# A change to a kernel

A Trainium2 kernel in raw Bass. Each change is traced through the code before it is run; then its result is given, and at the end why.

## The inputs

From the reference program:

~~~python
D_MODEL = 1024
BATCH = 1
SEQ = 256
DEPTH = 2
CTX_LEN = 256
GRID_W = 64
HEAD_DIM = 64
BRANCH_WIDTH = 512
N_BRANCH = 3
CONV_WIDTH = BRANCH_WIDTH
CONV_K = 3
NA_HEADS = BRANCH_WIDTH // HEAD_DIM
NA_WIDTH = NA_HEADS * HEAD_DIM
NA_ROWS_MAX = 8
NA_COLS = 16
NA_QCOL_BLOCK = 16
NA_KCOL_BLOCK = 32
SW_Q_HEADS = BRANCH_WIDTH // HEAD_DIM
SW_KV_HEADS = 2
SW_Q_WIDTH = SW_Q_HEADS * HEAD_DIM
SW_KV_WIDTH = SW_KV_HEADS * HEAD_DIM
SW_WINDOW = 128
SW_BLOCK = 128
ROPE_BASE = 10000.0
ROPE_AXIS_FREQS = HEAD_DIM // 4
N_EXPERTS = 16
EXPERT_FF = 1024
CAPACITY_FACTOR = 2
RMS_EPS = 1e-6
NEG = -1e30
IN_SPLITS = [CONV_WIDTH] * 3 + [NA_WIDTH] * 3 + [SW_Q_WIDTH, SW_KV_WIDTH, SW_KV_WIDTH] + [D_MODEL] * N_BRANCH
IN_WIDTH = 3 * CONV_WIDTH + 3 * NA_WIDTH + SW_Q_WIDTH + 2 * SW_KV_WIDTH + N_BRANCH * D_MODEL
kernel_name = 'hybrid_dit_conv_natten_swa_ec_moe'
_drawn_inputs = setup_inputs
def setup_inputs(seed: int = 0) -> dict:
    key = jax.random.key(seed)
    ks = jax.random.split(key, 19)
    D = D_MODEL
    def nrm(k, shape, scale):
        return jax.random.normal(k, shape, jnp.float32) * scale
    return {
        'x': nrm(ks[0], (BATCH, SEQ, D), 1.0),
        'c': nrm(ks[1], (BATCH, D), 1.0),
        'ctx': nrm(ks[2], (BATCH, CTX_LEN, D), 1.0),
        'c_ctx': nrm(ks[3], (D,), 1.0),
        'w_ada': nrm(ks[4], (DEPTH, D, 6 * D), 0.5 * D ** -0.5),
        'b_ada': nrm(ks[5], (DEPTH, 6 * D), 0.02),
        'g_mix': 1.0 + nrm(ks[6], (DEPTH, D), 0.02),
        'w_in': nrm(ks[7], (DEPTH, D, IN_WIDTH), D ** -0.5),
        'conv_w': nrm(ks[8], (DEPTH, CONV_K, CONV_WIDTH), CONV_K ** -0.5),
        'na_rpb': nrm(ks[9], (DEPTH, NA_HEADS, 2 * NA_ROWS_MAX - 1, 2 * NA_COLS - 1), 0.1),
        'sw_sink': nrm(ks[10], (DEPTH, SW_Q_HEADS), 0.5),
        'w_branch': nrm(ks[11], (DEPTH, N_BRANCH, BRANCH_WIDTH, D), BRANCH_WIDTH ** -0.5),
        'w_out': nrm(ks[12], (DEPTH, D, D), D ** -0.5),
        'g_ffn': 1.0 + nrm(ks[13], (DEPTH, D), 0.02),
        'w_router': nrm(ks[14], (DEPTH, D, N_EXPERTS), D ** -0.5),
        'w_exp_gate': nrm(ks[15], (DEPTH, N_EXPERTS, D, EXPERT_FF), D ** -0.5),
        'w_exp_up': nrm(ks[16], (DEPTH, N_EXPERTS, D, EXPERT_FF), D ** -0.5),
        'w_exp_down': nrm(ks[17], (DEPTH, N_EXPERTS, EXPERT_FF, D), EXPERT_FF ** -0.5),
        'g_final': 1.0 + nrm(ks[18], (D,), 0.02),
    }
def setup_inputs(seed=0):
    import zlib
    import numpy as np
    out = dict(_drawn_inputs(seed))
    spreads = {}
    factors = {'g_mix': 4.159, 'na_rpb': 45.019, 'sw_sink': 8.0, 'g_ffn': 5.275, 'g_final': 8.302}
    for name, (base, spread) in spreads.items():
        noise = np.random.default_rng([zlib.crc32(name.encode()), seed]).standard_normal(out[name].shape)
        drawn = base * np.exp(spread * noise) if base else spread * noise
        out[name] = __import__('jax').numpy.asarray(drawn.astype(out[name].dtype))
    for name, factor in factors.items():
        out[name] = (out[name] * factor).astype(out[name].dtype)
    return out
~~~

## The kernel

This version passes the check below. Parts that the changes do not touch are left out, as marked.

~~~python
from contextlib import ExitStack
import numpy as np
import concourse.bass as bass
from concourse import mybir
D = 1024
SEQ = 256
CTX = 256
TOK = SEQ + CTX
DEPTH = 2
GRID_W = 64
HD = 64
BW = 512
NE = 16
# ... lines 14 to 17 left out
NTT = TOK // 128
# ... lines 19 to 22 left out
SLOT = 4096
# ... lines 24 to 34 left out
NBLK = 3
# ... lines 36 to 81 left out
        self.at = at
        self.b = b
        self.bank = bank
        self.before = before
# ... lines 86 to 102 left out
        self.half = half
# ... lines 104 to 121 left out
        self.ns = ns
# ... lines 123 to 148 left out
        self.tiles = tiles
# ... lines 150 to 158 left out
class Plan:
# ... lines 160 to 162 left out
        self.tiles = self.turn = self.act = self.dve = 0
# ... lines 164 to 174 left out
        self.sums = 0
# ... lines 176 to 185 left out
    def tile(self, act=False, dve=False, bank=None, counted=True):
# ... lines 187 to 189 left out
        if own:
            bank = self.turn % NBLK
# ... lines 192 to 213 left out
        before = [free] if free else [c for a, b, c in self.occupants if a < hi and lo < b]
# ... lines 215 to 235 left out
def make_plan():
# ... lines 237 to 292 left out
    def ada(l, c, loaded=None, buffer=0):
        def go():
            halves = loaded or [P.load([(0, (4, 512), ("w_ada", l, 512 * c, 512, 4 * r, 4))]) for r in range(2)]
            v, half = c // 2, c % 2
            mm = P.tile(dve=True)
# ... lines 298 to 309 left out
    def window_ada(l, c, pieces):
        mm = P.tile(act=True)
# ... lines 312 to 318 left out
    for l in range(DEPTH):
        P.layer = l
        last = l == DEPTH - 1
# ... lines 322 to 532 left out
        for p in range(KB):
# ... lines 534 to 537 left out
            sums = dpair(0, p)
# ... lines 539 to 541 left out
        for p in range(KB):
            nxt, atoms = qk("sw", p + 1) if p + 1 < KB else (None, [])
            sums = dpair(1, p)
            if last:
                mid = len(sums) // 2
                now = ((4,), (5, 6), (7,), (8,))[p]
                sums = sums[:mid] + [("call", ada(l, now[0]))] + sums[mid:] + [("call", ada(l, c)) for c in now[1:]]
# ... lines 549 to 604 left out
        ns = 1 if last else 2
# ... lines 606 to 660 left out
        lt, at = P.tile(dve=True), P.tile(dve=True, bank=3)
# ... lines 662 to 720 left out
def hybrid_dit_kernel(nc, A, out):
# ... lines 722 to 728 left out
    with ctx:
# ... lines 730 to 738 left out
        def sb(name, shape, at, dt=f32):
            return nc.alloc_sbuf_tensor_at(name, shape, dt, offset=at)
        R_X = region(16384)
        R_RING = region(NRING * 16384)
        R_HT = R_RING + 6 * 16384
        R_WS = region(8192 * NWS)
        R_MRG = region(16384)
        R_PT = region(12288)
        R_P = region(4096)
        R_BIAS = region(2048)
        R_GT = region(2048)
        R_QT = region(2048)
        R_VSW = region(2048)
        X = sb("X", [128, NTT, D], R_X)
# ... lines 753 to 780 left out
        FT = [sb(f"FT{i}", [128, TOK], R_P + 2048 * i) for i in range(2)]
# ... lines 782 to 788 left out
        XN = sb("XN", [128, NTT, D], R_MRG)
# ... lines 790 to 792 left out
        SQA = sb("SQA", [128, 512], R_BIAS)
# ... lines 794 to 811 left out
        STB = [sb(f"STB{i}", [128, SEQ], R_GT + 1024 * i) for i in range(2)]
        YE = sb("YE", [128, 512], R_WS + 18432)
        GF = sb("GF", [128, D], R_RING + 4 * SLOT)
        CONST = sb("CONST", [128, sum(CONST_W)], region(4 * sum(CONST_W)))
        at = [sum(CONST_W[:i]) for i in range(len(CONST_W) + 1)]
        IDENT = CONST[:, at[0]:at[1]]
# ... lines 818 to 835 left out
        SM = sb("SM", [128, 176], region(704))
        SS, VV, SD, RS, NW = (SM[:, 4 * i:4 * i + 4] for i in range(5))
# ... lines 838 to 848 left out
        SSP = SM[:, 112:128].rearrange("p (t i) -> p t i", i=4)
# ... lines 850 to 854 left out
        BANK = [ctx.enter_context(nc.psum_tensor(f"bank{i}", [128, 512], f32)) for i in range(8)]
        BLK, SB_, TB, PVB = BANK, BANK[3:5], BANK[5:7], BANK[7]
        GAB, UAB, XGB, HTB, YAB, SCB = BANK[0], BANK[1], BANK[2:4], BANK[4], BANK[5], BANK[6:8]
        LGB, LATE = BANK[7], BANK[4:7]
        def sem(name):
            return ctx.enter_context(nc.semaphore(name))
# ... lines 861 to 927 left out
        stb_ready = sem("stb_ready")
        sc_ready = sem("sc_ready")
        x_added = sem("x_added")
        gf_in = sem("gf_in")
        gained = sem("gained")
        out_scaled = [sem(f"out_scaled{t}") for t in range(2)]
        dve_chain = sem("dve_chain")
        act_chain = sem("act_chain")
        zeroed = sem("zeroed")
        sem_named = {"dve_evicted": dve_evicted, "qk_ready": qk_ready, "mrg_ready": mrg_ready, "ht_ready": ht_ready, "pv_ready": pv_ready}
        w_in = [sem(f"w_in{j}") for j in range(NWIN)]
        expert_in = [sem(f"expert_in{j}") for j in range(max(NSL))]
        tail_in = [sem(f"tail_in{j}") for j in range(8)]
        chunk_used = sem("chunk_used")
        half_used = sem("half_used")
        NS = [2] * (DEPTH - 1) + [1]
        ADDS = [4 * n for n in NS]
        ADD0 = [NE * sum(ADDS[:l]) for l in range(DEPTH + 1)]
        def slot_pieces(l, i):
            j = ORDER[l][i]
            if j < NRING:
                return [ring[:, SLOT * j:SLOT * j + SLOT].rearrange("p (k n) -> p k n", k=4)]
            if j == NRING + 2:
                return [turned_rows[:], CONST[:, at[1]:at[1] + D].rearrange("p (k n) -> p k n", k=1)]
# ... lines 952 to 956 left out
            return ORDER[l][c % NSL[l]] == NRING + 1 and c + NSL[l] < NCH - 2
        def expert_row(l, c, k):
            pieces = slot_pieces(l, c % NSL[l])
            piece, r = [(piece, r) for piece in pieces for r in range(piece.shape[1])][k]
            return piece[:, r, :]
# ... lines 962 to 967 stand in the diff
        def released(t):
            return (dve_evicted, t.dve) if t.dve else (act_evicted, t.act)
        def source(ref):
            name, i, c0, n = ref[:4]
            a = A[name]
            if name == "w_branch":
                a = a.rearrange("l b k n -> (l b) k n")
            rows = slice(128 * ref[4], 128 * (ref[4] + ref[5])) if len(ref) > 4 else slice(None)
# ... lines 976 to 990 left out
        def x_tile(d, ntt):
            return X[:, 0:ntt, 128 * d:128 * d + 128]
        def bcast_rows(row):
            return bass.AP(tensor=row.tensor, offset=row.offset, ap=[[0, 128]] + list(row.ap))
        NCONST, NLATE = 10, DEPTH + 2
        block = ctx.enter_context(nc.Block())
        @block.sync
        def _(sp):
            sp.dma_start(IDENT, A["consts"][:, 0:128]).then_inc(const_in, 16)
            def load_expert(l, c, halves=None):
# ... lines 1001 to 1008 left out
                for i, to in enumerate(pieces):
# ... lines 1010 to 1013 left out
            for l in range(DEPTH + 1):
                for s in P.steps[l]:
                    if s.kind == "load":
# ... lines 1017 to 1020 left out
                        if s.chunk is P.chunks[1]:
                            sp.dma_start(X[:, 0:2, :], A["x"].rearrange("o (t p) d -> p (o t) d", p=128)).then_inc(x_in, 16)
                            sp.dma_start(X[:, 2:4, :], A["ctx"].rearrange("o (t p) d -> p (o t) d", p=128)).then_inc(ctx_in, 16)
# ... lines 1024 to 1029 left out
                    elif s.kind == "gt2_bias":
                        sp.wait_ge(pv_ready, s.sets)
                        G = 2 * (s.l + 1)
                        rows, cols = 128 // G, D // G
# ... lines 1034 to 1051 left out
                    elif s.kind == "final":
                        sp.wait_ge(chunk_used, last_in_slot(DEPTH - 1, ORDER[DEPTH - 1].index(1)))
                        sp.dma_start(GF[:], bcast_rows(A["g_final"])).then_inc(gf_in, 16)
                        sp.wait_ge(out_scaled[0], 1)
                        sp.dma_start(out[0, 0:128, :], XN[:, 0, :]).then_inc(out_written, 16)
                        sp.wait_ge(out_written, 32)
        @block.gpsimd
        def _(pool):
# ... lines 1060 to 1068 left out
            pool.wait_ge(rpb_in, 16 * DEPTH)
# ... lines 1070 to 1075 left out
            pool.wait_ge(rpb_saved, 16 * DEPTH)
            for l in range(DEPTH):
                for s in P.steps[l]:
                    if s.kind == "bias":
# ... lines 1080 to 1082 left out
                        if l > waited_layer:
                            waited_layer = l
                            pool.wait_ge(x_added, ADD0[l])
# ... lines 1086 to 1126 left out
        def _(act):
            chain = [0]
            norms = [0]
            def link(ins):
                chain[0] += 1
                ins.then_inc(act_chain, 1)
                act.wait_ge(act_chain, chain[0])
            def norm(s):
                nc.scalar.activation(PRIME[:, 15 + norms[0]:16 + norms[0]], IDENT[:, 0:1], ACT.Sqrt)
                for i in range(s.ntt):
                    tt = i
                    if s.layer == DEPTH:
                        act.wait_ge(x_added, ADD0[DEPTH])
                    elif s.layer > 0:
                        tt = 2 * (i % 2) + i // 2
                        act.wait_ge(x_added, ADD0[s.layer] - ADDS[s.layer - 1] + 2 * (i + 1))
# ... lines 1143 to 1166 left out
            for l in range(DEPTH + 1):
                for s in P.steps[l]:
# ... lines 1169 to 1173 left out
                    elif kind == "split":
# ... lines 1175 to 1178 left out
                        elif s.layer and b.buffer == NWS - 1 and b.out == "ac" and b.i == NWS - 1:
                            act.wait_ge(x_added, ADD0[s.layer])
# ... lines 1181 to 1186 left out
                    elif kind == "presquare":
# ... lines 1188 to 1190 left out
                        for tt in range(s.ntt):
                            if s.d == 0:
                                part, junk = X[:, tt, 0:512], SQA[:]
                            else:
                                part, junk = X[:, tt, 512:768], SQA[:, 0:256]
# ... lines 1196 to 1200 left out
                    elif kind == "xt":
                        act.wait_ge(blk_ready, s.tile.ready)
                        nc.scalar.copy(XT[l][:, s.d, 0:SEQ * s.ns], BLK[s.tile.bank][:, 0:SEQ * s.ns]).then_inc(act_evicted, 1)
# ... lines 1204 to 1213 left out
                    elif kind == "done":
# ... lines 1215 to 1220 left out
                        elif b.out == "v":
                            if l == 0 and b.i == 1:
                                act.wait_ge(rpb_tiled, DEPTH)
# ... lines 1224 to 1280 left out
                    elif kind == "route":
# ... lines 1282 to 1286 left out
                        nc.scalar.activation(PRIME[:, 10 + l:11 + l], IDENT[:, 0:1], ACT.Exp)
                        act.wait_ge(dve_evicted, s.lt.dve)
                        nc.scalar.activation(AFF[:, :, 0:s.ns, :], AFF[:, :, 0:s.ns, :], ACT.Exp).then_inc(aff_exp, 1)
                        def late_bank(i):
                            a = s.early[i]
                            act.wait_ge(blk_ready, a.tile.ready)
                            nc.scalar.copy(MBW[l][i % 2][:], BLK[a.tile.bank][:]).then_inc(act_evicted, 1)
                        late_bank(0)
                        act.wait_ge(rs_ready, norms[0])
                        for tt in range(s.ns, s.ntt):
                            last = nc.scalar.activation(XN[:, tt, :], X[:, tt, :], ACT.Copy, scale=RS[:, tt:tt + 1])
# ... lines 1298 to 1302 left out
                    elif kind == "moe":
                        G = 2 if s.ns == 2 else 4
                        tw, nw = 128 // G, D // G
                        def keep(n):
                            for b in range(s.ns):
                                act.wait_ge(gathered, XG0[l] + s.ns * n + b + 1)
                                nc.scalar.copy(XG[b][:], XGB[b][:]).then_inc(xg_ready, 1)
                        keep(0)
                        for e in range(NE):
# ... lines 1312 to 1318 left out
                            act.wait_ge(hid_turned, e0 + 1)
                            hidt = HIDT[l][e % 2][:, :, 0:tw].rearrange("p (h c) t -> p c h t" if G == 2 else "p (c h) t -> p c h t", h=G)
                            nc.scalar.activation(hidt, HTB[:, 0:8 * tw].rearrange("p (c h t) -> p c h t", h=G, t=tw), ACT.Copy,
                                                 scale=0.5).then_inc(hidt_ready, 1)
                            act.wait_ge(gates_turned, e0 + 1)
                            nc.scalar.copy(STB[e % 2][:], HTB[:, 0:SEQ]).then_inc(stb_ready, 1)
# ... lines 1325 to 1336 stand in the diff
                        act.wait_ge(rs_ready, norms[0])
                        nc.scalar.activation(XN[:, 1, :], XN[:, 1, :], ACT.Copy, scale=RS[:, 1:2]).then_inc(out_scaled[1], 1)
                        act.wait_ge(out_scaled[1], 1)
                        act.dma_start(out[0, 128:256, :], XN[:, 1, :]).then_inc(out_written, 16)
        @block.vector
        def _(dve):
            chain = [0]
            counts = dict(norm=0, route=0)
            def link(ins):
                chain[0] += 1
                ins.then_inc(dve_chain, 1)
                dve.wait_ge(dve_chain, chain[0])
# ... lines 1349 to 1352 left out
            def root(ntt):
                n = counts["norm"]
                nc.vector.tensor_scalar(VV[:, 0:ntt], SS[:, 0:ntt], 1.0 / D, EPS, ALU.mult, ALU.add).then_inc(var_ready, 1)
                dve.wait_ge(var_ready, n)
                dve.wait_ge(std_ready, n)
                link(nc.vector.reciprocal(RS[:, 0:ntt], SD[:, 0:ntt]))
                link(nc.vector.tensor_tensor(NW[:, 0:ntt], RS[:, 0:ntt], RS[:, 0:ntt], ALU.mult))
                link(nc.vector.tensor_tensor(NW[:, 0:ntt], NW[:, 0:ntt], VV[:, 0:ntt], ALU.mult))
                link(nc.vector.tensor_scalar(NW[:, 0:ntt], NW[:, 0:ntt], -0.5, 1.5, ALU.mult, ALU.add))
                nc.vector.tensor_tensor(RS[:, 0:ntt], RS[:, 0:ntt], NW[:, 0:ntt], ALU.mult).then_inc(rs_ready, 1)
                dve.wait_ge(rs_ready, n)
            def finish_modulation(s, turned, sums, reduced, natural=False):
                reduced(nc.vector.tensor_reduce(sums, turned, AX.X, ALU.add))
                m = MOD[:, s.l, s.v, 4 * s.half:4 * s.half + 4, :]
                c0, g0 = 48 * s.l + 8 * s.v + 4 * s.half, 96 + 8 * s.l + 4 * s.half
                bias, gain = COLS[:, c0:c0 + 4], COLS[:, g0:g0 + 4]
                ffn = COLS[:, C_FFN:NCOLS].rearrange("p (k r) -> p r k", r=NROW3)
                if natural:
                    m, gain = SCN[:, 4 * s.half:4 * s.half + 4, :], COLS[:, g0 + 16:g0 + 20]
                elif s.v in (SH2, SC2):
                    bias, gain = ffn[:, 4 * s.l + 2 * (s.v - SH2) + s.half, :], ffn[:, 8 + 2 * s.l + s.half, :]
                bias, gain = (v.unsqueeze(2).broadcast_to((128, 4, 2)) for v in (bias, gain))
                add = nc.vector.tensor_tensor(m, sums, bias, ALU.add)
                if s.v in (SH1, SH2):
                    add.then_inc(mod_ready, 1)
                elif s.v == GT1:
                    link(add)
                    nc.vector.tensor_scalar(m, m, 0.5, None, ALU.mult).then_inc(mod_ready, 1)
                else:
                    link(add)
                    link(nc.vector.tensor_scalar(m, m, 1.0, None, ALU.add))
                    nc.vector.tensor_tensor(m, m, gain, ALU.mult).then_inc(mod_ready, 1)
            def by_column(bank):
                return bank[:].rearrange("p (k j c) -> p k c j", k=4, j=4)[:, :, 0:2, :]
            for l in range(DEPTH + 1):
                for s in P.steps[l]:
                    kind = s.kind
                    if kind == "pre":
                        link(nc.vector.memset(CS[:], 0.0))
                        dve.wait_ge(act_evicted, s.tile.act)
                        link(nc.vector.scalar_tensor_tensor(T2, TC, 1.0, COLS[:, C_COND:C_CONV], ALU.add, ALU.mult))
                        nc.vector.tensor_scalar(CS[:, :, 0:2].rearrange("p k s -> p s k"), T2.rearrange("p (s k) -> p s k", s=2),
                                                0.5, None, ALU.mult).then_inc(cs_ready, 1)
# ... lines 1396 to 1401 left out
                    elif kind == "ada":
                        dve.wait_ge(blk_ready, s.tile.ready)
                        nc.vector.tensor_copy(MB[s.buffer][:], BLK[s.tile.bank][:]).then_inc(dve_evicted, 1)
                    elif kind == "ada2":
                        if s.v == GT2V:
# ... lines 1407 to 1409 left out
                            nc.vector.tensor_tensor(g2, BLK[s.out[0].bank][64 * s.half:64 * s.half + 64, :], g2, ALU.add).then_inc(dve_evicted, 1)
# ... lines 1411 to 1423 left out
                    elif kind == "trmod":
                        dve.wait_ge(act_evicted, s.tile.act)
                        link(nc.vector.tensor_copy(HH[:, s.k, :], FT[s.k % 2][:]))
                        nc.vector.tensor_tensor(HL[:, s.k, :], FT[s.k % 2][:], HH[:, s.k, :].bitcast(f32), ALU.subtract).then_inc(ht_ready, 1)
                    elif kind == "done":
# ... lines 1429 to 1433 left out
                        if b.out == "ax":
# ... lines 1435 to 1438 left out
                            nc.vector.tensor_tensor(U[:, b.i, 0:ns, 1:SEQ + 1], t[:, 0:b.n].rearrange("p (s t) -> p s t", s=ns),
                                                    AC[:, b.i, 0:b.n].rearrange("p (s t) -> p s t", s=ns), ALU.mult).then_inc(dve_evicted, 1)
                        elif b.out == "ab":
# ... lines 1442 to 1450 left out
                            nc.vector.tensor_tensor(ct, ct, t[:, 0:b.n].rearrange("p (s t) -> p s t", s=ns), ALU.mult).then_inc(dve_evicted, 1)
# ... lines 1452 to 1456 left out
                        elif b.out == "nq":
                            dve.wait_ge(act_evicted, b.tile.act)
                            nc.vector.scalar_tensor_tensor(QS[b.p % 2][:, 1, 0:b.n], t[:, 0:b.n], HD ** -0.5,
                                                           QS[b.p % 2][:, 0, 0:b.n].bitcast(f32), ALU.mult, ALU.subtract).then_inc(dve_evicted, 1)
# ... lines 1461 to 1463 left out
                        elif b.out == "br":
                            dve.wait_ge(act_evicted, b.gate.tile.act)
                            g, m = GT[:, 0:b.n], MRG[l][:, b.d, 0:b.n]
                            if b.i == 0:
                                nc.vector.scalar_tensor_tensor(m, g, 1.0, t[:, 0:b.n], ALU.add, ALU.mult).then_inc(dve_evicted, 1)
                            else:
                                nc.vector.scalar_tensor_tensor(g, g, 1.0, t[:, 0:b.n], ALU.add, ALU.mult).then_inc(dve_evicted, 1)
# ... lines 1471 to 1476 left out
                    elif kind == "finish":
                        b = s.blk
                        ns = b.n // SEQ
                        if b.out == "v":
                            dve.wait_ge(blk_ready, b.out_tile.ready)
                            dst = V[:, :, 128 * b.i:128 * b.i + 128] if b.i < KB else VS[:]
                            nc.vector.tensor_copy(dst, BLK[b.out_tile.bank][:].rearrange("p (t c) -> p t c", t=NTT)).then_inc(dve_evicted, 1)
# ... lines 1484 to 1491 left out
                        elif b.out == "out":
                            dve.wait_ge(blk_ready, b.out_tile.ready)
                            xs = x_tile(b.d, 2 * ns)
                            nc.vector.tensor_tensor(xs, xs, BLK[b.out_tile.bank][:, 0:b.n].rearrange("p (t c) -> p t c", t=2 * ns), ALU.add).then_inc(dve_evicted, 1)
# ... lines 1496 to 1511 left out
                    elif kind == "router_bias":
                        dve.wait_ge(blk_ready, s.tile.ready)
                        nc.vector.tensor_reduce(SUMJ[:], IDENT.rearrange("p (j r) -> p r j", j=4), AX.X, ALU.add).then_inc(summer_ready, 1)
                        nc.vector.tensor_copy(BR, BLK[s.tile.bank][:, 0:2 * NE].rearrange("p (q e) -> p q e", q=2)).then_inc(dve_evicted, 1)
                    elif kind == "score":
                        for x in s.pair:
# ... lines 1518 to 1523 left out
                            if x.qt < 2:
# ... lines 1525 to 1532 left out
                                nc.vector.tensor_reduce(NM[u2], MX[u2], AX.X, ALU.max, negate=True).then_inc(max_ready, 1)
                            elif x.br == "na":
                                if x.u >= 2:
                                    dve.wait_ge(turn_ready, x.u - 1)
                                nc.vector.tensor_reduce(NM[u2], sc[:, 0:CTX], AX.X, ALU.max, negate=True).then_inc(max_ready, 1)
                            else:
# ... lines 1539 to 1541 left out
                                nc.vector.tensor_scalar(NM[u2], MX[u2][:, 0:1], sink, -1.0, ALU.max, ALU.mult).then_inc(max_ready, 1)
                    elif kind == "normalise":
# ... lines 1544 to 1556 left out
                        nc.vector.tensor_scalar(PB[u2][:, 0:n], PB[u2][:, 0:n], RSM[u2], None, ALU.mult).then_inc(norm_ready, 1)
                    elif kind == "o_low":
# ... lines 1559 to 1561 left out
                        cols = slice(SEQ * st.grp, SEQ * st.grp + SEQ)
                        nc.vector.tensor_tensor(OL[l][ob][:, st.p, cols], PVB[:, 0:SEQ], OH[l][ob][:, st.p, cols].bitcast(f32), ALU.subtract).then_inc(o_ready, 1)
                    elif kind == "route":
# ... lines 1565 to 1572 left out
                        link(nc.vector.tensor_tensor(lt, BLK[s.lt.bank][:, 0:NE * ntt].rearrange("p (t e) -> p t e", e=NE),
                                                     RS[:, 0:ntt].unsqueeze(2).broadcast_to((128, ntt, NE)), ALU.mult))
                        lq = lt.rearrange("p (q j) e -> p q j e", j=2)
                        link(nc.vector.tensor_tensor(lq, lq, BR[:, 0:ns, :].unsqueeze(2).broadcast_to((128, ns, 2, NE)), ALU.add))
                        link(nc.vector.tensor_reduce(RMX[:, 0:ntt], lt, AX.X, ALU.max, negate=True))
# ... lines 1578 to 1583 left out
                        link(nc.vector.tensor_reduce(rs, aff, AX.X, ALU.add))
                        link(nc.vector.reciprocal(RSUM[:, 0:ntt], RSUM[:, 0:ntt]))
                        nc.vector.tensor_tensor(aff, aff, rs.unsqueeze(3).broadcast_to((128, 2, ns, NE)), ALU.mult).then_inc(aff_ready, 1)
                        R = NE * ns
                        dve.wait_ge(blk_ready, s.at.ready)
                        nc.vector.tensor_copy(WK[0:R, :], BLK[s.at.bank][0:R, 0:SEQ]).then_inc(dve_evicted, 1)
# ... lines 1590 to 1595 left out
                        nc.vector.tensor_tensor(CODE[0:R, :], CUM[0:R, :], MASK[0:R, :], ALU.mult).then_inc(code_ready, 1)
                        dve.wait_ge(blk_ready, s.code.ready)
                        nc.vector.tensor_copy(CODT[l][:, :, 0:ns, :].rearrange("p j s e -> p j (s e)"),
                                              BLK[s.code.bank][:, 0:64].rearrange("p (j r) -> p j r", j=2)[:, :, 0:R]).then_inc(dve_evicted, 1)
# ... lines 1600 to 1605 left out
                        for i, a in enumerate(s.early):
                            dve.wait_ge(late_turned, a.turned)
                            if a.v == GT2V:
                                if i == 0:
                                    dve.wait_ge(gt2_in, 32 + 64)
                                for c in range(2):
                                    rows = slice(64 * a.half + 32 * c, 64 * a.half + 32 * c + 32)
# ... lines 1613 to 1615 left out
                    elif kind == "moe":
                        G = 2 if s.ns == 2 else 4
                        tw, nw = 128 // G, D // G
                        adds, add0, xe0 = ADDS[l], ADD0[l], 2 * NPAIR * l
                        def scale(n):
                            for h in range(2):
# ... lines 1622 to 1624 left out
                                if s.ns == 2:
                                    got = XGB[h][:].rearrange("p (a e t) -> p a e t", a=8, e=2)
                                else:
                                    got = XGB[0][:].rearrange("p (a h e t) -> p h a e t", a=4, h=2, e=2)[:, h]
                                nc.vector.tensor_tensor(rows, got, sc.unsqueeze(2).unsqueeze(3).broadcast_to((128, 4 * s.ns, 2, CAP)), ALU.mult).then_inc(xe_scaled, 1)
# ... lines 1630 to 1636 stand in the diff
                            else:
                                parts = [(0, c) for c in range(4)]
                            for i, (tile, c) in enumerate(parts):
                                dve.wait_ge(sc_ready, a0 + i + 1)
                                if s.ns == 2:
                                    xs, ys = X[:, tile, 512 * c:512 * c + 512], banks[i][:]
                                else:
                                    xs, ys = X[:, 0:2, 256 * c:256 * c + 256], banks[i][:].rearrange("p (j n) -> p j n", j=2)
                                nc.vector.tensor_tensor(xs, xs, ys, ALU.add).then_inc(x_added, 1)
# ... lines 1646 to 1651 left out
                        def weigh(e):
# ... lines 1653 to 1655 left out
                            for j in range(2):
                                for q in range(s.ns):
                                    last = nc.vector.tensor_scalar(sg[:, j, :, q, :], SLOTS.unsqueeze(1).broadcast_to((128, G, CAP)), CODT[l][:, j, q, e:e + 1],
                                                                   AFF[:, j, q, e:e + 1], ALU.is_equal, ALU.mult)
# ... lines 1660 to 1663 left out
                        for e in range(NE):
# ... lines 1665 to 1668 left out
                            nc.vector.scalar_tensor_tensor(TH[l][:, 0:nw], TH[l][:, 0:nw], 1.0, GAB[:, 0:nw], ALU.add, ALU.mult).then_inc(silu_ready, 1)
# ... lines 1670 to 1674 left out
                            nc.vector.tensor_tensor(HID[l][:, 0:nw], TH[l][:, 0:nw], UAB[:, 0:nw], ALU.mult).then_inc(hid_ready, 1)
                            if e % 2 == 0 and n < NPAIR:
                                scale(n)
                                if n + 2 < NPAIR:
                                    pick(n + 2)
                        add_rows(NE - 2)
# ... lines 1681 to 1693 stand in the diff
            def open_tile(t):
                if t.before is not None:
                    sem_, v = released(t.before)
                    pe.wait_ge(sem_, v)
                return BLK[t.bank]
            def modulation(s, halves=(0, 1)):
                t = open_tile(s.tile) if 0 in halves else BLK[s.tile.bank]
                for kk in halves:
# ... lines 1702 to 1704 left out
                    for j in range(4):
                        last = mm(t[32 * j:32 * j + 32, :], CS[:, 4 * kk + j, :], w[:, j, :], start=kk == 0, stop=kk == 1,
                                  tile_position=(0, 32 * j))
# ... lines 1708 to 1710 left out
            for l in range(DEPTH):
                first_block = True
                for s in P.steps[l]:
                    kind = s.kind
                    if kind == "pre":
                        pe.wait_ge(const_in, 16 * NCONST)
                        t = open_tile(s.tile)
                        nc.tensor.transpose(t[:, 0:NROW1], ROWS[0:NROW1, 0, :], IDENT[0:NROW1, 0:NROW1])
                        nc.tensor.transpose(t[:, NROW1:C_FFN], ROWS[0:NROW2, 1, :], IDENT[0:NROW2, 0:NROW2])
                        for k in range(4):
                            last = nc.tensor.transpose(t[:, C_FFN + NROW3 * k:C_FFN + NROW3 * k + NROW3], ROWS3[:, k::4], IDENT[0:NROW3, 0:NROW3])
# ... lines 1722 to 1725 left out
                    elif kind == "xt":
                        pe.wait_ge(dve_evicted, s.blk.out_tile.dve)
                        t = open_tile(s.tile)
                        for tt in range(2 * s.ns):
                            last = nc.tensor.transpose(t[:, 128 * tt:128 * tt + 128], x_tile(s.d, 2 * s.ns)[:, tt, :], IDENT)
                        last.then_inc(blk_ready, 1)
                        xt_act = s.tile.act
                    elif kind == "logits":
# ... lines 1734 to 1737 left out
                        for j in range(4):
                            last = mm(LGB[32 * j:32 * j + 32, 0:n], WS2[:, 4 * s.d + j, :, :].rearrange("p q e -> p (q e)"), XT[l][:, 4 * s.d + j, 0:n],
                                      start=s.d == 0, stop=s.d == 1, tile_position=(0, 32 * j))
                        if s.d == 1:
                            last.then_inc(logits_ready, 1)
                    elif kind == "router_bias":
                        t = open_tile(s.tile)
                        for k in range(KD):
                            last = mm(t[:, 0:2 * NE], SLOTS[:, 0:1].broadcast_to((128, 128)), SHW[:, k, :, :].rearrange("p q e -> p (q e)"),
                                      start=k == 0, stop=k == KD - 1)
                        last.then_inc(blk_ready, 1)
                    elif kind == "ada2":
                        pe.wait_ge(dve_evicted, s.tile.dve)
                        if s.v == GT2V:
                            t = open_tile(s.out[0])
                            mm(t[:], SELB[:, 1, :], MB[s.buffer][:], start=True, stop=True).then_inc(blk_ready, 1)
                        else:
                            t = open_tile(s.out[0])
                            for k in range(4):
                                cols = slice(k, 512, 4) if s.v in (SH2, SC2) else slice(128 * k, 128 * k + 128)
# ... lines 1758 to 1794 left out
                    elif kind == "finish":
# ... lines 1796 to 1802 left out
                        elif b.out in ("sk", "sq"):
# ... lines 1804 to 1807 left out
                            mm(t[:, 0:SEQ], ROT, QT[:, 0:SEQ], start=True, stop=True).then_inc(rot_ready, 1)
                    elif kind == "score":
# ... lines 1810 to 1814 left out
                        for i, (qp, kp) in enumerate(((0, 0), (0, 1), (1, 0))):
                            for x in s.pair:
                                rows = slice(64 * x.hh, 64 * x.hh + 64)
                                k = KS[x.p % 2][rows, kp, k0:TOK] if x.br == "na" else dup[rows, kp, x.p // 2, k0:TOK]
                                last = mm(SB_[x.u % 2][:, 0:x.nk], QS[x.p % 2][rows, qp, q0:q0 + 128], k, start=i == 0, stop=i == 2,
                                          tile_position=(64 * x.hh, 0))
# ... lines 1821 to 1830 left out
                    elif kind == "pv":
# ... lines 1832 to 1836 left out
                        for c in range(n):
                            for hh in range(2):
# ... lines 1839 to 1841 left out
                                last = mm(PVB[64 * hh:64 * hh + 64, 0:SEQ], v, buf[:, hh, c, :], start=c == 0, stop=c == n - 1,
                                          tile_position=(0, 64 * hh))
                        last.then_inc(pv_ready, 1)
                    elif kind == "route":
# ... lines 1846 to 1874 left out
                        for j in range(2):
                            last = nc.tensor.transpose(t[:, 32 * j:32 * j + R], CODE[0:R, 128 * j:128 * j + 128], IDENT[0:R, 0:R])
                        last.then_inc(blk_ready, 1)
                    elif kind == "moe":
                        G = 2 if s.ns == 2 else 4
                        tw, nw = 128 // G, D // G
                        adds, add0, xg0, xe0 = ADDS[l], ADD0[l], XG0[l], 2 * NPAIR * l
                        xep = XEP[s.ns - 1]
                        def gather(n):
# ... lines 1884 to 1890 left out
                            if s.ns == 2:
                                parts = [[(XGB[h][64 * q:64 * q + 64, :], q, 2 * q, h, 64 * q) for q in range(2)] for h in range(2)]
                            else:
                                parts = [[(XGB[0][64 * h:64 * h + 64, :], 0, 0, h, 64 * h) for h in range(2)]]
                            for side in parts:
                                for j in range(2):
                                    for bank, q, tt, h, at_ in side:
                                        last = mm(bank, SELP[n % 2][:, j, q, :, :].rearrange("p e t -> p (e t)"), XN[:, tt + j, 512 * h:512 * h + 512],
                                                  start=j == 0, stop=j == 1, tile_position=(0, at_))
                                last.then_inc(gathered, 1)
                        def turn_rows(n):
                            for b in range(s.ns):
                                pe.wait_ge(xg_ready, xg0 + s.ns * n + b + 1)
                                for k in range(4):
                                    last = nc.tensor.transpose(XGB[b][:, 128 * k:128 * k + 128], XG[b][:, k::4], IDENT)
                                last.then_inc(xt_turned, 1)
                        def product(out_bank, stationary, c0, spread, rows=None, between=None):
                            for k in range(KD):
# ... lines 1909 to 1918 left out
                                for g in range(G):
                                    last = mm(out_bank[tw * g:tw * g + tw, 0:nw], stationary(k), w[:, g::G] if spread else w[:, nw * g:nw * g + nw],
                                              start=k == 0, stop=k == KD - 1, tile_position=(0, tw * g))
                                if k % 4 == 3:
                                    last.then_inc(chunk_used, 1)
                                elif k % 4 == 1 and by_halves(l, c):
                                    last.then_inc(half_used, 1)
                                if between:
                                    between(k)
                        def scatter(e, first, n):
                            e0, a0, banks = NE * l + e, add0 + adds * e, scatter_banks(e, s.ns)
# ... lines 1930 to 1935 stand in the diff
                                if s.ns == 2:
                                    j, q, c = i // 4, i // 2 % 2, i % 2
                                    rows = slice(64 * c + 32 * q, 64 * c + 32 * q + 32)
                                    last = mm(banks[i][:], STB[e % 2][rows, 128 * j:128 * j + 128], YE[rows, :], start=True, stop=True,
                                              tile_position=(64 * c + 32 * q, 0))
                                else:
                                    rows = slice(32 * i, 32 * i + 32)
                                    for j in range(2):
                                        last = mm(banks[i][:, 256 * j:256 * j + 256], STB[e % 2][rows, 128 * j:128 * j + 128], YE[rows, 0:256],
                                                  start=True, stop=True, tile_position=(32 * i, 0))
                                last.then_inc(sc_ready, 1)
# ... lines 1947 to 1956 left out
                        def turn_hidden(e):
# ... lines 1958 to 1961 left out
                            if 1 < e < NE - 1:
                                pe.wait_ge(x_added, add0 + adds * (e - 1))
                            for c in range(8 // G):
                                cols = slice(c, 512, 4) if G == 2 else slice(128 * c, 128 * c + 128)
                                last = nc.tensor.transpose(HTB[:, 128 * c:128 * c + 128], HID[l][:, cols], IDENT)
                            last.then_inc(hid_turned, 1)
                        def turn_gates(e):
# ... lines 1969 to 1971 left out
                            for j in range(2):
                                last = nc.tensor.transpose(HTB[:, 128 * j:128 * j + 128], SELG[l][:, j, :], IDENT)
                            last.then_inc(gates_turned, 1)
                        def down(e, between=None):
                            if NE * l + e:
                                pe.wait_ge(ye_ready, NE * l + e)
                            if 0 < e < NE - 1:
                                pe.wait_ge(x_added, add0 + adds * e)
# ... lines 1980 to 1982 left out
                        gather(0)
                        turn_rows(0)
                        for e in range(NE):
                            n = e // 2 + 1
                            product(GAB, chosen(e), GATE_AT[e], G == 4, e // 2 if e % 2 == 0 else None, scatter_between(e - 2) if e > 1 else None)
# ... lines 1988 to 1993 stand in the diff
                                down(e - 1, lambda k: turn_hidden(e) if k == 3 else None)
                            else:
                                turn_hidden(e)
                            turn_gates(e)
                        scatter(NE - 2, 0, 4)
                        down(NE - 1, scatter_between(NE - 2))
                        scatter(NE - 1, 0, adds)
# ... lines 2001 to 2020 left out
~~~

## The check

Each version is built for the chip and then run in the instruction-level simulator with its race detector on. The run must end, and the outputs must be finite and agree with the reference within bounds. A version can fail by a data race, a semaphore race, a deadlock, NaN or inf, wrong values, a read of memory that it has not written, or a refusal by the build. The simulator fills memory that was never written with NaN and refuses most reads of bytes that still belong to an earlier tile.

## Change 1, to the kernel above

~~~diff
--- before.py
+++ after.py
@@ -962,6 +962,8 @@
         NPAIR = NE // 2
         XG0 = [NPAIR * sum(NS[:l]) for l in range(DEPTH + 1)]
         def scatter_banks(e, ns):
+            if ns == 1 and e >= NE - 2:
+                return [SCB[0], SCB[1], XGB[0], XGB[1]]
             if e < NE - 1:
                 return ([SCB[0], SCB[1]] + ([HTB, YAB] if e < NE - 2 else [GAB, UAB])) * ns
             return ([GAB, UAB, XGB[0], XGB[1], HTB, SCB[0], SCB[1], YAB] if ns == 2 else [GAB, UAB, XGB[0], XGB[1]])
@@ -1325,12 +1327,12 @@
                     elif kind == "final":
                         s.ntt = 2
                         nc.scalar.activation(PRIME[:, 15 + norms[0]:16 + norms[0]], IDENT[:, 0:1], ACT.Sqrt)
-                        for half in range(2):
-                            act.wait_ge(x_added, ADD0[DEPTH] - 2 + 2 * half)
-                            for t in range(2):
-                                last = nc.scalar.activation(FT[t][:], X[:, t, 512 * half:512 * half + 512], ACT.Square, accum_out=SSP[:, t, half:half + 1])
-                                if half == 0:
-                                    link(last)
+                        sums = scatter_banks(NE - 1, 1)
+                        for i, junk in enumerate((FT[0][:], FT[1][:], XN[:, 0, 0:512], XN[:, 0, 512:1024])):
+                            act.wait_ge(sc_ready, ADD0[DEPTH] - 3 + i)
+                            last = nc.scalar.activation(junk, sums[i][:], ACT.Square, accum_out=SSP[:, i // 2, i % 2:i % 2 + 1])
+                            if i < 3:
+                                link(last)
                         last.then_inc(sq_ready, 1)
                         root(s)
                         act.wait_ge(gained, 1)
@@ -1630,7 +1632,11 @@
                         def add_rows(e):
                             e0, a0 = NE * l + e, add0 + adds * e
                             dve.wait_ge(chunk_used, NCH * l + DOWN_AT[e] + 2)
+                            if s.ns == 1 and e == NE - 1:
+                                dve.wait_ge(sc_ready, a0)
                             nc.vector.tensor_tensor(YE[:, 0:nw], YAB[:, 0:nw], GT2[l][:, 0:nw], ALU.mult).then_inc(ye_ready, 1)
+                            if s.ns == 1 and e >= NE - 2:
+                                return
                             banks = scatter_banks(e, s.ns)
                             if s.ns == 2:
                                 parts = [(2 * q + j, c) for j in range(2) for q in range(2) for c in range(2)]
@@ -1681,13 +1687,20 @@
                         add_rows(NE - 1)
                     elif kind == "final":
                         counts["norm"] += 1
-                        dve.wait_ge(x_added, ADD0[DEPTH])
+                        sums = scatter_banks(NE - 1, 1)
+                        dve.wait_ge(sc_ready, ADD0[DEPTH])
                         dve.wait_ge(gf_in, 16)
-                        nc.vector.tensor_tensor(XN[:, 1, :], X[:, 1, :], GF[:], ALU.mult).then_inc(gained, 1)
+                        for half in range(2):
+                            cols = slice(512 * half, 512 * half + 512)
+                            last = nc.vector.tensor_tensor(XN[:, 1, cols], sums[2 + half][:], GF[:, cols], ALU.mult)
+                        last.then_inc(gained, 1)
                         dve.wait_ge(sq_ready, counts["norm"] - counts["route"])
                         link(nc.vector.tensor_tensor(SS[:, 0:2], SSP[:, 0:2, 0], SSP[:, 0:2, 1], ALU.add))
                         root(2)
-                        nc.vector.scalar_tensor_tensor(XN[:, 0, :], X[:, 0, :], RS[:, 0:1], GF[:], ALU.mult, ALU.mult).then_inc(out_scaled[0], 1)
+                        for half in range(2):
+                            cols = slice(512 * half, 512 * half + 512)
+                            last = nc.vector.scalar_tensor_tensor(XN[:, 0, cols], sums[half][:], RS[:, 0:1], GF[:, cols], ALU.mult, ALU.mult)
+                        last.then_inc(out_scaled[0], 1)
         @block.tensor
         def _(pe):
             mm = nc.tensor.matmul
@@ -1930,6 +1943,13 @@
                             if first == 0:
                                 pe.wait_ge(ye_ready, e0 + 1)
                                 pe.wait_ge(stb_ready, min(e0 + 2, NE * l + NE))
+                            if s.ns == 1 and e >= NE - 2:
+                                for i, j in ((0, 0), (2, 0), (1, 1), (3, 1), (1, 0), (3, 0), (0, 1), (2, 1)):
+                                    last = mm(banks[2 * j + i // 2][:, 256 * (i % 2):256 * (i % 2) + 256], STB[e % 2][32 * i:32 * i + 32, 128 * j:128 * j + 128],
+                                              YE[32 * i:32 * i + 32, 0:256], start=False, stop=e == NE - 1, tile_position=(32 * i, 0))
+                                    if i % 2 != j:
+                                        last.then_inc(sc_ready, 1)
+                                return
                             if a0 + first:
                                 pe.wait_ge(x_added, a0 + first)
                             for i in range(first, first + n):
@@ -1988,6 +2008,10 @@
                             if e % 2 == 0 and n < NPAIR:
                                 gather(n)
                             product(UAB, chosen(e), UP_AT[e], G == 4)
+                            if s.ns == 1 and e == NE - 1:
+                                pe.wait_ge(x_added, add0 + adds * (NE - 2))
+                                for i, bank in enumerate(scatter_banks(e, s.ns)):
+                                    mm(bank[:], IDENT, X[:, i // 2, 512 * (i % 2):512 * (i % 2) + 512], start=True, stop=False)
                             if e % 2 == 0 and n < NPAIR:
                                 turn_rows(n)
                             if e:
~~~

### Trace

1. The hunks, in order.
 - `scatter_banks`: for `ns == 1` and experts 14 and 15 it now gives `[SCB[0], SCB[1], XGB[0], XGB[1]]`, banks 6, 7, 2, 3.
 - ScalarE `final`: squares read those four banks instead of X. Junk goes to FT0, FT1 and the halves of `XN[:, 0]`; waits are on `sc_ready` instead of `x_added`.
 - VectorE `add_rows`: expert 15 waits `sc_ready >= a0` before writing YE. Experts 14 and 15 return before any add, so eight `x_added` increments go.
 - VectorE `final`: reads the banks and writes XN in halves; waits `sc_ready`, not `x_added`.
 - PE `scatter`: eight accumulating matmuls of 256 columns for experts 14 and 15, with four increments.
 - PE expert loop: at e = 15 a wait on `x_added`, then four identity matmuls of X into the banks.

2. Constants. NS = [2, 1], so ADDS = [8, 4] and ADD0 = [0, 128, 192]. In layer 1 expert e has a0 = 128 + 4e: 180 for 13, 184 for 14, 188 for 15. `x_added` now stops at 184.

3. Does any wait still want more than 184? PE's `scatter` returns before `pe.wait_ge(x_added, a0 + first)`. `down` waits only for `0 < e < NE - 1`, so its largest value is 128 + 56 = 184. `turn_hidden(14)` wants 180 and skips 15. Both `final` blocks now use `sc_ready`. `norm` still has `act.wait_ge(x_added, ADD0[DEPTH])`, but the printed `final` calls `root(s)`, not `norm`. No printed path reaches a value above 184.

4. Can the new PE wait hang? It wants 128 + 4·14 = 184, which is expert 13's last add. At e = 15, n = 8, so no `turn_rows` follows, and `down(14)` is next with the same wait of 184. The new wait therefore asks nothing that the following call did not already ask.

5. Are the four banks free for the preload? Banks 6 and 7 held expert 13's scatter; VectorE reads them before its `x_added` reaches 184. Bank 2 last held pair 7, gathered and turned at e = 12: PE's `turn_rows` waits `xg_ready` for ScalarE's copy, and VectorE's `scale(7)` stands earlier in its queue than expert 13's adds. Bank 3 is unused by layer 1's gathers (`XGB[0]` only) and its tile from `route` was read earlier on VectorE. X is complete at 184 and is not written again. Closed by `pe.wait_ge(x_added, add0 + adds * (NE - 2))`.

6. Preload mapping: bank index b gets tile b // 2, half b % 2. Scatter writes `banks[2 * j + i // 2]` at column 256·(i % 2), with YE rows 32i and STB columns 128j. The old code put part i in X columns 256·i of tile j. For i = 3, j = 1 that is bank index 3, column 256, hence column 768 of tile 1. They agree.

7. Accumulation bits. The preload has `start=True` over 128 partitions and 512 columns; the Trainium skill's PSUM page says a first matmul clears the bank's bits and sets those of its own columns. Scatter has `start=False`, so it adds. Between preload and scatter 15 the printed PE writes other than scatter 14's go to YAB (5) and HTB (4), so no other start clears the bits. The stop flag comes with expert 15, once per column range. IDENT, X, STB and YE are float32 by `sb`'s default or the constants they slice. The operands are SBUF and the outputs are one bank each.

8. Could two row tiles write one bank at once? Issue order by bank index is 0,1,2,3,0,1,2,3, with row tiles 0,2,1,3,1,3,0,2. The fifth matmul (tile 1, bank 0) must follow the third on the same row tile, which itself starts after the first. The sixth follows the fourth likewise. The seventh and eighth come after the fifth and sixth, hence after the third and fourth that used their banks. The order separates each pair by a matmul of equal length on the same row tile.

9. `sc_ready`: increments where `i % 2 != j`, at (1,0), (3,0), (0,1), (2,1). These complete banks 0, 1, 2, 3 in that order. Expert 14 takes 184 to 188, expert 15 takes 188 to 192. ScalarE waits 192 − 3 + i = 189..192 for bank index i, matching exactly. PE is the only incrementer and its matmuls end in order.

10. YE reuse. Expert 15's YE write waits 188, and the fourth increment is on the last matmul of scatter 14, so all reads have ended. PE's scatter 14 needs `ye_ready` 31 from the earlier `add_rows(14)` and `stb_ready` 32 from gates turned before it. No cycle arises. Expert 14's YE write follows `add_rows(13)`, which waited all four of scatter 13.

11. Is scatter 14 issued twice? `scatter(NE - 2, 0, 4)` runs all eight matmuls. `scatter_between(NE - 2)` under `down(15)` has left-out lines. Four parts are all that layer 1 has per expert, and the passing count of `sc_ready` leaves none for that call to issue. Only a call with a zero count would now matter, and none is shown.

12. New junk in `XN[:, 0]`: PE's last XN read is `gather(7)`, before scatter 15 in its queue. VectorE writes `XN[:, 0]` only after `sq_ready`, which follows the linked squares. VectorE's first write is `XN[:, 1]`, disjoint. `SSP[:, i // 2, i % 2]` matches tile and half.

13. VectorE operands: each instruction has one PSUM tensor plus GF in SBUF, and the `scalar_tensor_tensor` a pointer scalar in SBUF too. That respects the PSUM page's limit of one PSUM input. `gained` and `out_scaled[0]` sit on the second half, behind the first in order.

14. Do ScalarE and VectorE meet in a bank? VectorE reads bank indices 2 and 3 after 192 and `gf_in`; ScalarE squares 0, 1, 2, 3 in turn, and no semaphore separates its reads of 2 and 3 from VectorE's. The Trainium skill's PSUM page counts read against read as a collision, so this is a real exposure on the chip. By schedule, PE's last four matmuls sit on four row tiles and end close together. ScalarE then spends two linked squares of roughly 600 ns on 0 and 1 while VectorE takes 2 and 3 at roughly 650 ns each. ScalarE reaches 2 about when VectorE is in 3, and 3 after VectorE is done, unless `gf_in` is late. The data cannot differ between two reads in any order. The exposure stays open: it bites only if the detector treats unordered reads as a conflict or the timing slips.

15. Weighing. Counts, mapping, accumulation bits, YE reuse and bank reuse all close. The riskiest new access is VectorE's read of `sums[2 + half]` beside ScalarE's square of the same bank; it is a read-read pair, kept apart only by the order in which the two engines take the banks. Behind it stands the unseen `scatter_between`. A pass is the likelier result, with a bank conflict as the main alternative.

Verdict before the run: it passes the check (chance of passing: 64 in 100).

### Result

The version failed with a data race.

~~~text
PsumBankConflict: PSUM bank conflict (core 0): PE WRITE(bank6) and the earlier PE WRITE(bank6) both use PSUM bank 6, partitions 0-31, and nothing orders them: the earlier instruction is PE instruction #7743 and engine PE is only synchronized with PE instructions through #7742. PSUM collision: two Tensor Engine matmuls from different row tiles (stationary operands at SBUF partitions 0 and 32, tiling mode 32x128) write the same PSUM bank quadrant (partitions 0-127 and 0-127) without ordering. The PE array runs different row tiles of one tiling mode concurrently; on trn2 this is NRT error 1004 (PSUM_COLLISION) at 4 or more fp32 columns per matmul and silently wrong sums at 1-2 columns.
Prior Instruction I-16281 :  PE Matmult wait:S[stb_ready]>=32 out=[dt.float32@bank6_set:[[512, 128], [1, 256]]] in=[dt.float32@YE_148_set:[[512, 32], [1, 256]], dt.float32@STB0_146_set:[[256, 32], [1, 128]]] start_tensor_calc=False stop_tensor_calc=False tile_size=(32, 128) tile_position=(0, 0) 
Current Instruction I-16285 :  PE Matmult out=[dt.float32@bank6_set+256:[[512, 128], [1, 256]]] in=[dt.float32@YE_148_set+16384:[[512, 32], [1, 256]], dt.float32@STB0_146_set+8192:[[256, 32], [1, 128]]] start_tensor_calc=False stop_tensor_calc=False tile_size=(32, 128) tile_position=(32, 0)  update:S[sc_ready]++1
~~~

## Trying a fix

Both instructions are PE matmuls of expert 14's scatter: I-16281 is (i, j) = (0, 0), row tile 0, columns 0-255 of bank 6; I-16285 is (1, 0), row tile 32, columns 256-511. `banks[2 * j + i // 2]` puts two row tiles in each bank. #7743 is the earlier write; the synchronization reaches only #7742. Step 8 counted the matmuls between them as order, but queue order does not order different row tiles. All four banks need a completion wait between the fourth and fifth matmuls. The fourth can take one of four increments, leaving totals unchanged; ScalarE's waits then become 190, 191, 192, 192. Expert 15 follows expert 14 through `ye_ready`. Step 14's unordered reads of `sums[2 + half]` also need order: VectorE should wait for `sq_ready` first.

~~~diff
--- before.py
+++ after.py
@@ -1330,5 +1330,5 @@
                         sums = scatter_banks(NE - 1, 1)
                         for i, junk in enumerate((FT[0][:], FT[1][:], XN[:, 0, 0:512], XN[:, 0, 512:1024])):
-                            act.wait_ge(sc_ready, ADD0[DEPTH] - 3 + i)
+                            act.wait_ge(sc_ready, min(ADD0[DEPTH] - 2 + i, ADD0[DEPTH]))
                             last = nc.scalar.activation(junk, sums[i][:], ACT.Square, accum_out=SSP[:, i // 2, i % 2:i % 2 + 1])
                             if i < 3:
@@ -1691,4 +1691,5 @@
                         dve.wait_ge(sc_ready, ADD0[DEPTH])
                         dve.wait_ge(gf_in, 16)
+                        dve.wait_ge(sq_ready, counts["norm"] - counts["route"])
                         for half in range(2):
                             cols = slice(512 * half, 512 * half + 512)
@@ -1948,6 +1949,8 @@
                                     last = mm(banks[2 * j + i // 2][:, 256 * (i % 2):256 * (i % 2) + 256], STB[e % 2][32 * i:32 * i + 32, 128 * j:128 * j + 128],
                                               YE[32 * i:32 * i + 32, 0:256], start=False, stop=e == NE - 1, tile_position=(32 * i, 0))
-                                    if i % 2 != j:
+                                    if (i, j) in ((3, 1), (1, 0), (3, 0), (2, 1)):
                                         last.then_inc(sc_ready, 1)
+                                    if (i, j) == (3, 1):
+                                        pe.wait_ge(sc_ready, a0 + 1)
                                 return
                             if a0 + first:
~~~

The wait at 185, then at 189, separates the two row tiles of every bank. Expert 14 still ends at 188 and expert 15 at 192, so the other counts stand. ScalarE reads a bank only after its second row tile. VectorE's earlier `sq_ready` wait forms no cycle, because the squares need only `sc_ready`. The left-out `scatter_between` remains the main risk: a zero-count call would repeat expert 14's matmuls. A pass is likely. Chance of passing: 83 in 100.

The patched version stopped with an error in the simulator.

~~~text
RuntimeError: I-16339: start=False matmul into bank6 outside an open accumulation group in that PSUM bank (none started, already stopped, or the data belongs to another group): missing start=True?
~~~

### A second try, on top of the first

The first try removed its fault: no bank conflict is named any more, and a second fault that it hid shows. The message names a `start=False` matmul into bank 6 with no open group. One preload matmul opens the bank's group over 512 columns. Expert 14 has `stop=False` throughout. In expert 15, `stop=e == NE - 1` also sits on (0, 0), bank 6's first write, so the group ends before (1, 0) writes columns 256-511; I-16339 is most likely that one. Step 7 took the stop as one per column range, but the message speaks of the bank. The other three banks have the same slip. The stop belongs on each bank's second write, where `i % 2 != j`. Limiting the list by `n` also answers step 11's zero-count call.

~~~diff
--- before.py
+++ after.py
@@ -1946,7 +1946,7 @@
                                 pe.wait_ge(stb_ready, min(e0 + 2, NE * l + NE))
                             if s.ns == 1 and e >= NE - 2:
-                                for i, j in ((0, 0), (2, 0), (1, 1), (3, 1), (1, 0), (3, 0), (0, 1), (2, 1)):
+                                for i, j in ((0, 0), (2, 0), (1, 1), (3, 1), (1, 0), (3, 0), (0, 1), (2, 1))[:2 * n]:
                                     last = mm(banks[2 * j + i // 2][:, 256 * (i % 2):256 * (i % 2) + 256], STB[e % 2][32 * i:32 * i + 32, 128 * j:128 * j + 128],
-                                              YE[32 * i:32 * i + 32, 0:256], start=False, stop=e == NE - 1, tile_position=(32 * i, 0))
+                                              YE[32 * i:32 * i + 32, 0:256], start=False, stop=e == NE - 1 and i % 2 != j, tile_position=(32 * i, 0))
                                     if (i, j) in ((3, 1), (1, 0), (3, 0), (2, 1)):
                                         last.then_inc(sc_ready, 1)
~~~

Each bank's group now stays open from the preload through expert 15's second write there, and closes just before ScalarE's read. Both printed calls pass n = 4, so all eight matmuls and four increments remain, and the counts 185, 188, 189 and 192 stand. The risk is a stop that counts only for its own columns, leaving the first half open at the read; the message's wording by bank speaks against that. A pass is likely. Chance of passing: 82 in 100.

The patched version passed the check.

The run confirms that the wait and the later stop satisfy the check; the patched version was not run on a chip. The patch cures the collision. The slice `[:2 * n]` guards against a call in left-out lines, which is a guess; no run tested it or the `sq_ready` wait alone. Given up: bank 2's own increment, and VectorE's `XN[:, 1]` product beside ScalarE's squares, where ordering banks 2 and 3 would have been enough.

## Why change 1 failed

The deciding rule is on the Trainium skill's PSUM page: different row tiles may not write one bank at the same time, and software must synchronise them. The old part loop gave each row tile its own `banks[i]`, with start and stop in every matmul.

The second fault rests on the check's rule that a stop on a matmul that writes all 128 partitions closes the whole bank's group. On trn2, by the same page, the last-matmul flag has no observable effect, so moving the stop answers the check alone. Whether the unordered writes would overlap was not run on a chip.

The trace in hindsight. Step 8 went wrong. It listed the right bank and row-tile sequence, then closed with "The order separates each pair by a matmul of equal length on the same row tile." That took timing for ordering.

Step 7 passed the stop flag as "once per column range", although its preload had opened one group over the whole bank. The first try left that line, and its run showed the fault.

Step 14 did find that ScalarE and VectorE read banks 2 and 3 without a semaphore, but then let estimated durations soften it. The PSUM page counts reads against reads as collisions, and colliding readers mostly get wrong data. So its sentence "The data cannot differ between two reads in any order." is false where the two reads meet. The patched version orders them by the earlier `sq_ready` wait. Whether the exposure would have been reported was not run.

Step 9's "its matmuls end in order" rests on the TensorE page and is not what failed.

To carry over. When matmuls of one tiling mode with different row positions in `tile_position` are made to write the same partition quadrant of one PSUM bank, look for a semaphore wait or an explicit drain between them; spacing in the queue does not order row tiles, even at disjoint columns. Then, where one start has opened a group over the whole bank, check that the stop flag sits on the last write of that group, not on the last write to each column range.
